# A change to a kernel

A Trainium2 kernel in raw Bass. Each change is traced through the code before it is run; then its result is given, and at the end why.

## The inputs

From the reference program:

~~~python
D_MODEL = 1024
BATCH = 1
SEQ = 128
DEPTH = 2
DEC_BATCH = 1
DEC_SEQ = 512
PAST_LEN = 256
GRID_W = 64
GLA_HEADS = 4
GLA_DV = D_MODEL // 8
GLA_DK = GLA_DV // 2
GLA_RANK = 16
GLA_TAU = 16.0
GLA_CHUNK = 32
GMLP_CHUNK = 128
GMLP_CH = 128
GMLP_GROUPS = (D_MODEL // 2) // GMLP_CH
ATTN_HEADS = 8
ATTN_KV_HEADS = 2
ATTN_HEAD_DIM = 64
ATTN_GROUP = ATTN_HEADS // ATTN_KV_HEADS
WINDOW = 128
ATTN_BLOCK = 128
ROPE_BASE = 10000.0
BRANCH_W = D_MODEL // 2
N_BRANCH = 3
N_GROUPS = 4
EXPERTS_PER_GROUP = 4
N_EXPERTS = N_GROUPS * EXPERTS_PER_GROUP
TOP_K_IN_GROUP = 2
EXPERT_FF = D_MODEL // 4
LN_EPS = 1e-5
IN_WIDTHS = (GLA_HEADS * GLA_DK, GLA_HEADS * GLA_DK, GLA_HEADS * GLA_DV, GLA_HEADS * GLA_DV,
             GLA_RANK, GLA_RANK, 2 * GMLP_GROUPS * GMLP_CH,
             ATTN_HEADS * ATTN_HEAD_DIM, ATTN_KV_HEADS * ATTN_HEAD_DIM, ATTN_KV_HEADS * ATTN_HEAD_DIM,
             N_BRANCH * D_MODEL)
IN_COLS = sum(IN_WIDTHS)
F32 = jnp.float32
~~~

The reference program's inputs, by name, type and shape:

~~~text
x_prompt: float32 [1, 128, 1024]
x_sample: float32 [1, 512, 1024]
state_gla: float32 [1, 2, 2, 4, 64, 128]
cache_k: float32 [1, 2, 256, 2, 64]
cache_v: float32 [1, 2, 256, 2, 64]
c: float32 [1, 1024]
c_ctx: float32 [1024]
ada_w: float32 [2, 1024, 6144]
ada_b: float32 [2, 6144]
w_in: float32 [2, 1024, 6432]
gla_gate_w: float32 [2, 2, 16, 256]
gla_gate_b: float32 [2, 2, 256]
gla_norm_g: float32 [2, 512]
gmlp_ln_g: float32 [2, 512]
gmlp_ln_b: float32 [2, 512]
gmlp_ws: float32 [2, 4, 128, 128]
gmlp_bs: float32 [2, 4, 128]
attn_sink: float32 [2, 8]
w_branch: float32 [2, 3, 512, 1024]
w_out: float32 [2, 1024, 1024]
ln1_g: float32 [2, 1024]
ln1_b: float32 [2, 1024]
ln2_g: float32 [2, 1024]
ln2_b: float32 [2, 1024]
router_group_w: float32 [2, 1024, 4]
router_group_b: float32 [2, 4]
router_expert_w: float32 [2, 1024, 16]
router_expert_b: float32 [2, 16]
expert_w_gate: float32 [2, 16, 1024, 256]
expert_w_up: float32 [2, 16, 1024, 256]
expert_w_down: float32 [2, 16, 256, 1024]
~~~

## The kernel

This version passes the check below. Parts that the changes do not touch are left out, as marked.

~~~python
from contextlib import ExitStack
import numpy as np
import concourse.bass as bass
from concourse import mybir
F32, I32, BF16 = mybir.dt.float32, mybir.dt.int32, mybir.dt.bfloat16
ALU, ACT, AXL = mybir.AluOpType, mybir.ActivationFunctionType, mybir.AxisListType
P = 128
D = 1024
KD = D // P
DEPTH = 2
T = 5
TOK = T * P
HALF = TOK // 2
CTX = 256
GRID_W = 64
GLA_H, DK, DV, RANK = 4, 64, 128, 16
PAIRS = GLA_H // 2
GLA_TAU = 16.0
HEADS, KV_HEADS, HD = 8, 2, 64
# ... lines 20 to 26 left out
TILES = 26
BIG = 1e30
C_AQ, C_AK, C_AV, C_AG, C_LR, C_U, C_V, C_CQ, C_CK, C_MG = 0, 256, 512, 1024, 1536, 1568, 2080, 2592, 3104, 3360
V_COND, V_NEXT, V_ADA, V_NORM, V_GB, V_ROWS = 0, 16, 32, 80, 84, 88
UNITS = T * HEADS
MOD_FIRST, MOD_ALL = 8, 24
RING = 6
BLK = 2048
# ... lines 35 to 42 stand in the diff
    jobs, blocks = [], []
    def job(eng, *key):
        jobs.append((key, eng))
    def block(name, last):
        blocks.append((name, last))
# ... lines 48 to 58 left out
    for c in range(4):
        job("D", "z", c)
        name, col = ("vtok", C_V) if c < 2 else ("av", C_AV)
# ... lines 62 to 85 left out
    for c in range(5):
        if c < 4:
            job("A", "ktok", c)
        if c:
            job("D", "kv", c - 1)
    for p in range(PAIRS):
        for t in range(T + 1):
            if t < T:
                job("D", "gs", p, t)
                if rot_beside(p, t) is not None:
# ... lines 96 to 110 stand in the diff
                if q % 2 == 0:
                    block(("mg", half, n, q // 2), ("gate", half, n, q + 1))
                    block(("wb", half, n, q // 2), ("proj", half, n, q + 1))
                job("A", "gate", half, n, q)
                job("D", "proj", half, n, q)
                b = mod_beside(12 * half + 4 * n + q)
# ... lines 117 to 145 left out
    moved = {}
# ... lines 147 to 150 left out
        moved[key] = (eng, count[eng])
    assert len(blocks) % RING == 0
    return jobs, number, moved, blocks, moe_block
JOBS, NUMBER, MOVED, BLOCKS, MOE_BLOCK = build_tables()
# ... lines 155 to 161 stand in the diff
    _at += _width
CONST_W = _at
def const_tile():
    c = np.zeros((P, CONST_W), np.float32)
    r, q = np.arange(P)[:, None], np.arange(P)[None, :]
    def put(name, values):
        at, width = CONST[name]
        c[:, at:at + width] = values
    put("ident", r == q)
# ... lines 171 to 177 stand in the diff
        for i in range(quarter):
            swap[base + quarter + i, base + i] = -1.0
            swap[base + i, base + quarter + i] = 1.0
    put("swap", swap)
    freq = np.power(np.float32(10000.0), -np.arange(quarter, dtype=np.float32) / np.float32(quarter)).astype(np.float32)
    tok = np.arange(4 * P)
    row, col = (tok // GRID_W).astype(np.float32), (tok % GRID_W).astype(np.float32)
# ... lines 185 to 199 left out
def build_program(nc, A):
    with ExitStack() as ctx:
        def sb(name, width, dt=F32, parts=P):
            return ctx.enter_context(nc.sbuf_tensor(name, [parts, width], dt))
        per_layer = []
        def sem(name):
            per_layer.append(ctx.enter_context(nc.semaphore(name)))
            return per_layer[-1]
        const = sb("const", CONST_W)
        hT = sb("hT", KD * TOK)
        ring = sb("ring", RING * BLK)
        br = sb("br", 12 * TOK)
        mg = sb("mg", KD * TOK)
        xr = sb("xr", T * D)
        ar = sb("ar", 11904)
        vst = sb("vst", P)
# ... lines 216 to 222 stand in the diff
        sink = sb("sink", 2 * HEADS)
        rw = sb("rw", KD * LOGITS)
        rb = sb("rb", LOGITS)
# ... lines 226 to 232 stand in the diff
        ident = cst("ident")
        eps = cst("eps")
        h3 = hT[:, :].rearrange("p (k t) -> p k t", k=KD)
        br3 = br[:, :].rearrange("p (k t) -> p k t", k=12)
        mg3 = mg[:, :].rearrange("p (k t) -> p k t", k=KD)
        x3 = xr[:, :].rearrange("p (t d) -> p t d", t=T)
        av = xr[:, 0:2560].rearrange("p (t c) -> p t c", t=T)
# ... lines 240 to 242 left out
        late_rows = [xr[0:2, D * i:D * (i + 1)] for i in range(3)] + [small[0:2, :]]
        lng = br[:, 5120:5632]
# ... lines 245 to 253 stand in the diff
        ktok = [ar[:, 4480 + 640 * i:5120 + 640 * i] for i in range(2)]
        kvt = ar[:, 5760:7040].rearrange("p (t c) -> p t c", t=T)
        kT = ar[:, 7040:8320].rearrange("p (g t) -> p g t", g=KV_HEADS)
        kcT = ar[:, 8320:8832].rearrange("p (g t) -> p g t", g=KV_HEADS)
        ckn = ar[:, 8832:9088].rearrange("p (a c) -> p a c", a=2)
        cvn = ar[:, 9088:9344].rearrange("p (a c) -> p a c", a=2)
        lr = ar[:, 9344:9984]
# ... lines 261 to 270 left out
        R = {}
        at = 8448
        for name, width in (("lg", T * LOGITS), ("ge", 20), ("G", 20), ("gx", 20), ("gm", 5), ("gs", 5), ("gp", 5),
                            ("es", 20), ("e2", 20), ("E1", 20), ("E2", 20), ("m1", 5), ("m2", 5), ("dq", 5),
                            ("w1", 5), ("w2", 5), ("big", 80), ("M1", 80), ("M2", 80), ("M", 80), ("rk", 96),
                            ("cmp", 80), ("nt", 16), ("end", 16), ("base", 16), ("pos", 10), ("ex", TILES + 1),
                            ("exc", TILES * NE), ("pairs", TILES // 2)):
# ... lines 278 to 293 left out
        PS = ctx.enter_context(nc.psum_tensor("PS", [P, 4, 1024], F32))
        x_in = A["x"]
# ... lines 296 to 303 stand in the diff
        act_step, dve_step = sem("act_step"), sem("dve_step")
        acc_ready = sem("acc_ready")
        abs_done, softplus, decay_ready, exp_ready, qk_ready = (
            sem(n) for n in ("abs_done", "softplus", "decay_ready", "exp_ready", "qk_ready"))
# ... lines 308 to 314 stand in the diff
        gexp_in, gexp = sem("gexp_in"), sem("gexp")
        silu_ready = sem("silu_ready")
        xg_in = [sem(f"xg_in{i}") for i in range(2)]
        y_stored = [sem(f"y_stored{i}") for i in range(2)]
        yg_in = [[sem(f"yg_in{t}{w}") for w in range(2)] for t in range(T)]
        experts_done = sem("experts_done")
        x2_last = sem("x2_last")
        x2_scaled, places_ready = sem("x2_scaled"), sem("places_ready")
        mod_stored, mod_rows_in = sem("mod_stored"), sem("mod_rows_in")
        first_scaled, rs_ready, x_norm = sem("first_scaled"), sem("rs_ready"), sem("x_norm")
        yg_used, x2_done, out_stored, kv_out = sem("yg_used"), sem("x2_done"), sem("out_stored"), sem("kv_out")
        start_moved, start_filled, start_acc, start_step, cond_ready = (
            ctx.enter_context(nc.semaphore(n)) for n in ("start_moved", "start_filled", "start_acc", "start_step", "cond_ready"))
        start_landed = [ctx.enter_context(nc.semaphore(f"start_landed{i}")) for i in range(RING)]
# ... lines 329 to 331 left out
        def wait_filled(eng, key, more=0):
            eng.wait_ge(filled, NUMBER[key] + 1 + more)
            return slot(key)
        def wait_moved(eng, key, more=0):
            who, n = MOVED[key]
            eng.wait_ge(MOVED_SEM[who], n + more)
        def wait_slot(pe, key):
            n = NUMBER[key]
            if n >= 4:
                wait_moved(pe, JOBS[n - 4][0])
            return slot(key)
# ... lines 343 to 349 left out
        def tok2(ap):
            return ap.rearrange("p (h t) -> p h t", h=2)
# ... lines 352 to 358 stand in the diff
            def __call__(self, instruction):
                self.n += 1
                instruction.then_inc(self.semaphore, 1)
                self.eng.wait_ge(self.semaphore, self.n)
# ... lines 363 to 383 left out
        with nc.Block() as block:
            @block.scalar
            def _(act):
                at, width = 0, P + 3
                act.dma_start(const[:, at:width], A["const"][:, at:width]).then_inc(start_in, 16)
# ... lines 389 to 400 left out
                    sp.dma_start(ring[:, b % RING * BLK:(b % RING + 1) * BLK].rearrange("p (k c) -> p k c", k=KD),
                                 A["ada_w"][0, :, 256 * b:256 * (b + 1)].rearrange("(k p) c -> p k c", p=P)).then_inc(start_landed[b % RING], 16)
# ... lines 403 to 409 stand in the diff
            @block.tensor
            def _(pe):
                pe.wait_ge(start_in, 16 * 4)
                nc.tensor.transpose(PS[:, 0, 0:V_ADA], vst[0:V_ADA, :], ident[0:V_ADA, 0:V_ADA])\
# ... lines 414 to 432 left out
            def _(dve):
# ... lines 434 to 448 left out
                nc.vector.tensor_scalar(mod[:, 16:32], mod[:, 16:32], 1.0, None, ALU.add).then_inc(start_moved, 1)
        with nc.Fori(0, DEPTH) as l:
            with nc.Block() as block:
                next_layer = (l + 1) % DEPTH
                def block_source(l, name):
                    kind = name[0]
# ... lines 455 to 458 left out
                    if kind == "wb":
                        col = 512 * name[1] + 256 * name[3]
                        return A["w_branch"][l, name[2], :, col:col + 256].rearrange("(k p) c -> p k c", p=P)
                    if kind == "mg":
                        col = C_MG + name[2] * D + 512 * name[1] + 256 * name[3]
# ... lines 464 to 531 left out
                    yield rb[:, 0:NG], A["router_group_b"][l, :].partition_broadcast(P)
                    yield rb[:, NG:LOGITS], A["router_expert_b"][l, :].partition_broadcast(P)
# ... lines 534 to 542 stand in the diff
                        pool.dma_start(dst, src).then_inc(router_in, 16)
# ... lines 544 to 552 stand in the diff
                    for c in range(4):
                        wait_moved(pool, ("kv", c))
                        pool.dma_start(A["new_state"][l, c // 2, 2 * (c % 2):2 * (c % 2) + 2, :, :].rearrange("h k v -> (h k) v"),
                                       t1[:, c, 0, :]).then_inc(kv_out, 16)
                    pool.wait_ge(kv_out, 16 * 6)
# ... lines 558 to 561 left out
                    wait_filled(pool, ("pv", UNITS // 2 - 1))
# ... lines 563 to 565 left out
                    pool.wait_ge(x_copied, 16)
# ... lines 567 to 574 left out
                    pool.wait_ge(zeroed, 16)
# ... lines 576 to 590 left out
                    for t in range(T - 1):
# ... lines 592 to 595 left out
                        nc.gpsimd.tensor_tensor(x, x, bcA[:, 3, :], ALU.add).then_inc(x2_done, 1)
# ... lines 597 to 601 left out
                def _(pe):
                    def mm(out, lhsT, rhs, start, stop):
                        return nc.tensor.matmul(out, lhsT, rhs, start=start, stop=stop, skip_group_check=True)
                    def turn(out, in_):
                        n = in_.shape[0]
                        return nc.tensor.transpose(out, in_, ident[0:n, 0:n])
                    def feature_major(key, w, rhs3, cols, k0=0):
                        ps = wait_slot(pe, key)
                        k_n = w.shape[1]
                        m = cols.stop - cols.start
                        for h in range(2):
                            for k in range(k_n):
                                last = mm(ps[0:m, 512 * h:512 * h + HALF], w[:, k, cols], rhs3[:, k0 + k, HALF * h:HALF * (h + 1)],
                                          k == 0, k == k_n - 1)
                        last.then_inc(filled, 1)
                    def token_major(key, w, lhs3, t):
# ... lines 618 to 621 left out
                        last.then_inc(filled, 1)
                    def view(ap, k):
                        return ap.rearrange("p (k c) -> p k c", k=k)
                    pe.wait_ge(x_in_sem, 16)
                    pe.wait_ge(const_in, 16)
                    for k in range(KD):
                        ps = wait_slot(pe, ("hT", k))
                        for t in range(T):
                            last = turn(ps[:, P * t:P * (t + 1)], x3[:, t, P * k:P * (k + 1)])
                        last.then_inc(filled, 1)
                    pe.wait_ge(vectors_in, 16 * 4)
                    ps = wait_slot(pe, ("vec",))
                    turn(ps[:, 0:V_ROWS], vst[0:V_ROWS, :]).then_inc(filled, 1)
# ... lines 635 to 652 stand in the diff
                        for t in range(T):
                            token_major((name, c % 2, t), w, h3, t)
                    for name, col in (("ag", C_AG), ("u", C_U), ("cq", C_CQ)):
                        for c in range(4):
                            if c % 2 == 0:
                                w = view(wait_block(pe, ("win", col + P * c, 256)), KD)
# ... lines 659 to 666 left out
                    last.then_inc(filled, 1)
                    ps = wait_slot(pe, ("kcT",))
# ... lines 669 to 673 left out
                    last.then_inc(filled, 1)
                    for g in range(KV_HEADS):
                        wait_moved(pe, ("ckv", T - 1))
                        ps = wait_slot(pe, ("kT", g))
# ... lines 678 to 681 left out
                        last.then_inc(filled, 1)
                    def swapped(c):
                        wait_moved(pe, ("cq", c) if c < 4 else ("kT", c - 4))
                        ps = wait_slot(pe, ("rot", c))
                        src = br3[:, 8 + c, P:TOK] if c < 4 else kT[:, c - 4, P:TOK]
                        mm(ps[:, 0:4 * P], cst("swap"), src, True, True).then_inc(filled, 1)
                    pe.wait_ge(vn_ready, 1)
                    wait_moved(pe, ("wsT",))
                    for g in range(4):
# ... lines 691 to 693 left out
                        last.then_inc(filled, 1)
                    pe.wait_ge(qk_ready, 4)
                    for c in range(5):
                        if c < 4:
# ... lines 698 to 700 left out
                            last.then_inc(filled, 1)
                        if c:
                            wait_moved(pe, ("ktok", c - 1))
                            ps = wait_slot(pe, ("kv", c - 1))
                            for t in range(T):
                                for j in range(2):
                                    head = 2 * ((c - 1) % 2) + j
                                    last = mm(ps[64 * j:64 * j + 64, P * t:P * (t + 1)],
                                              ktok[(c - 1) % 2][:, P * t + 64 * j:P * t + 64 * j + 64],
                                              av[:, t, DV * head:DV * (head + 1)], True, True)
                            last.then_inc(filled, 1)
                    for p in range(PAIRS):
# ... lines 713 to 720 stand in the diff
                                                  mg3[rows, 2 * d + p, P * t:P * (t + 1)], True, True)
                                last.then_inc(filled, 1)
# ... lines 723 to 726 left out
                            if t:
                                u = t - 1
                                wait_moved(pe, ("gs", p, u))
# ... lines 730 to 742 stand in the diff
                        pe.wait_ge(square_ready, h + 1)
                        ps = wait_slot(pe, ("ms", h))
                        for half in range(2):
                            last = mm(ps[:, 512 * half:512 * half + HALF], cst("ones"), sq[h % 2][:, HALF * half:HALF * (half + 1)],
                                      True, True)
# ... lines 748 to 796 stand in the diff
                        pe.wait_ge(acc_ready, m + 1)
                        if b < MOD_FIRST:
                            last = column_sums(ps, acc[b % 2])
                        else:
                            for c in range(2):
                                mm(ps[0:2, 0:256], cst("pick")[:, c:c + 2], acc[b % 2][:, 256 * c:256 * (c + 1)], c == 0, False)
# ... lines 803 to 805 left out
                        last.then_inc(filled, 1)
                    pe.wait_ge(bra_ready, GLA_H)
                    pe.wait_ge(brb_ready, 4)
                    wait_moved(pe, ("pv", UNITS // 2 - 1))
                    for half in range(2):
                        for n in range(3):
                            for q in range(4):
                                if q % 2 == 0:
                                    w = view(wait_block(pe, ("mg", half, n, q // 2)), KD)
                                    wb = view(wait_block(pe, ("wb", half, n, q // 2))[:, 0:4 * 256], 4)
# ... lines 816 to 820 left out
                    def router_product(t):
# ... lines 822 to 826 left out
                        last.then_inc(filled, 1)
                    pe.wait_ge(router_in, 16 * 4)
                    w = [view(wait_block(pe, ("wout", cb)), KD) for cb in range(4)]
                    for t in range(T + 2):
                        for cb in range(4 if t < T else 0):
# ... lines 832 to 834 left out
                            last.then_inc(filled, 1)
# ... lines 836 to 874 left out
                    def rows_turned(j, n):
# ... lines 876 to 879 left out
                        last.then_inc(filled, 1)
                    def hidden_turned(j, n):
# ... lines 882 to 885 left out
                        last.then_inc(filled, 1)
# ... lines 887 to 908 left out
                def _(act):
                    step = Steps(act, act_step)
                    def f(out, in_, func, **kw):
                        return nc.scalar.activation(out, in_, func, **kw)
                    def moved(instruction):
                        instruction.then_inc(act_moved, 1)
                    for dst, src in vector_loads(l):
                        act.dma_start(dst, src).then_inc(vectors_in, 16)
                    def root(t, before):
                        act.wait_ge(var_ready, before + t + 1)
                        f(st[:, 40 + t:41 + t], st[:, 13 + 2 * t:14 + 2 * t], ACT.Sqrt, bias=eps).then_inc(std_ready, 1)
                    for k in range(1, KD, 2):
                        ps = wait_filled(act, ("hT", k))
# ... lines 922 to 928 stand in the diff
                    wait_moved(act, ("vec",))
                    for c in range(4):
# ... lines 931 to 933 left out
                        f(tok2(bufA), ps2(ps), ACT.Abs, bias=vec[:, V_GB + c:V_GB + c + 1]).then_inc(abs_done, 1)
                        act.wait_ge(abs_done, c + 1)
                        step(f(bufA, bufA, ACT.Exp, scale=-1.0))
                        f(bufA, bufA, ACT.Ln, bias=1.0).then_inc(softplus, 1)
# ... lines 938 to 944 left out
                        f(er[:, 15 * c:15 * c + 15], er[:, 15 * c:15 * c + 15], ACT.Exp, scale=1.0 / GLA_TAU).then_inc(exp_ready, 1)
# ... lines 946 to 949 left out
                    f(st[:, 40:45], st[:, 12:22].rearrange("p (t v) -> p t v", v=2)[:, :, 1], ACT.Sqrt, bias=eps).then_inc(std_ready, 1)
# ... lines 951 to 955 left out
                    ps = wait_filled(act, ("kcT",))
# ... lines 957 to 970 left out
                    def head_roots(heads):
                        for h in heads:
                            ps = wait_filled(act, ("ms", h))
                            step(f(tok2(sq[h % 2]), ps2(ps), ACT.Ln, scale=1.0 / DV, bias=eps))
                        for h in heads:
                            moved(f(sq[h % 2], sq[h % 2], ACT.Exp, scale=-0.5))
                    wait_moved(act, ("o", PAIRS - 1, T - 1))
# ... lines 978 to 1004 stand in the diff
                            for q in range(4):
                                ps = wait_filled(act, ("gate", half, n, q))
                                if m >= 2:
                                    before = divmod(m - 2, 12)
                                    wait_moved(act, ("proj", before[0], before[1] // 4, before[1] % 4))
# ... lines 1010 to 1025 left out
                    f(R["ge"], R["ge"], ACT.Exp).then_inc(gexp, 1)
                    act.wait_ge(gexp_in, 2)
                    f(R["dq"], R["dq"], ACT.Exp).then_inc(gexp, 1)
# ... lines 1029 to 1034 left out
                    def rows_stored(s, more, stores, tile):
# ... lines 1036 to 1039 left out
                        act.dma_start(rows[bass.ds(P * tile, P), :], ys[s % 2]).then_inc(y_stored[s % 2], 16)
# ... lines 1041 to 1075 left out
                def _(dve):
                    step = Steps(dve, dve_step)
                    V = nc.vector
                    def moved(instruction):
                        instruction.then_inc(dve_moved, 1)
                    def bc(ap, shape):
                        return ap.to_broadcast(shape)
                    def tt(out, a, b, op):
                        return V.tensor_tensor(out, a, b, op)
                    def stats(x, t, width):
                        parts = width // 512
# ... lines 1087 to 1100 left out
                    def modulation(b):
# ... lines 1102 to 1105 left out
                        vector, at = b // 4 - 2, 256 * (b % 4)
# ... lines 1107 to 1175 left out
                    for g in range(4):
                        ps = wait_filled(dve, ("mix", g))
                        bias = bc(bsb[:, P * g:P * (g + 1)].unsqueeze(1), [P, T, P])
# ... lines 1179 to 1181 left out
                        tt(br3[:, 4 + g, :], br3[:, 4 + g, :], tmp5, ALU.mult).then_inc(brb_ready, 1)
# ... lines 1183 to 1212 left out
                    def head_gated(h):
                        wait_moved(dve, ("ms", h))
                        wait_moved(dve, ("ag", h))
# ... lines 1216 to 1242 stand in the diff
                    m = 0
                    for half in range(2):
                        for n in range(3):
                            for q in range(4):
# ... lines 1247 to 1249 left out
                                ps = wait_filled(dve, ("proj", half, n, q))
                                wait_moved(dve, ("gate", half, n, q))
                                if n == 0:
                                    moved(tt(out, ps2(ps), tok2(sig[m % 2]), ALU.mult))
                                else:
                                    moved(tt(tok2(gtmp), ps2(ps), tok2(sig[m % 2]), ALU.mult))
                                    wait_moved(dve, ("proj", half, n, q))
                                    last = tt(out, out, tok2(gtmp), ALU.add)
                                    if n == 2:
                                        last.then_inc(merged, 1)
                                        dve.wait_ge(merged, 4 * half + q + 1)
# ... lines 1261 to 1376 left out
                            step(V.scalar_tensor_tensor(out=out, in0=yg[t][1], scalar=R["w2"][:, t:t + 1], in1=out,
                                                        op0=ALU.mult, op1=ALU.add))
# ... lines 1379 to 1393 left out
def launch_arrays(nc, arrays):
    A = {}
    for name, a in arrays.items():
        A[name] = nc.dram_tensor(f"in_{name}_dram", a.shape, mybir.dt.from_np(a.dtype), kind="ExternalInput").ap()
    for name, shape in _OUTS:
        A[name] = nc.dram_tensor(f"out_{name}_dram", shape, F32, kind="ExternalOutput").ap()
    A["mod_rows"] = nc.dram_tensor("mod_rows", (4, 2, D), F32, kind="Internal").ap()
    A["rows"] = nc.dram_tensor("rows", ((TILES + 1) * P, D), F32, kind="Internal").ap()
# ... lines 1402 to 1407 left out
    arrays["const"] = const_tile()
# ... lines 1409 to 1413 left out
~~~

## The check

Each version is built for the chip and then run in the instruction-level simulator with its race detector on. The run must end, and the outputs must be finite and agree with the reference within bounds. A version can fail by a data race, a semaphore race, a deadlock, NaN or inf, wrong values, a read of memory that it has not written, or a refusal by the build. The simulator fills memory that was never written with NaN and refuses most reads of bytes that still belong to an earlier tile.

## Change 1, to the kernel above

~~~diff
--- before.py
+++ after.py
@@ -35,8 +35,12 @@
 def rot_beside(p, t):
     c = 3 * p + t - 1
     return c if 1 <= t <= 3 else None
-def heads_beside(i):
-    return {3: (0, 1), 9: (2, 3)}.get(i, ())
+def heads_beside(u):
+    return {2: (0, 1), 5: (2, 3)}.get(u, ())
+def key_tiles(n):
+    local = [("new", m) for m in ([0] if n == 0 else range(max(1, n - 1), min(4, n + 1) + 1))]
+    cached = [] if n == 0 else [("old", 0), ("old", 1)]
+    return local + cached if n == 1 else cached + local
 def mod_beside(m):
     return (MOD_FIRST + m) % MOD_ALL
 def build_tables():
@@ -96,15 +100,17 @@
                     job("D", "rot", rot_beside(p, t))
             if t:
                 job("A", "o", p, t - 1)
-    for i in range(UNITS + 3):
-        for h in heads_beside(i):
+    for u in range(UNITS // 2 + 2):
+        for h in heads_beside(u):
             job("A", "ms", h)
-        if i < UNITS:
-            job("A", "s", i)
-        if 2 <= i < UNITS + 2:
-            job("A", "pT", i - 2)
-        if i >= 4 and i % 2 == 0:
-            job("D", "pv", (i - 4) // 2)
+        for i in (2 * u, 2 * u + 1):
+            if i < UNITS:
+                job("D", "s", i)
+        for i in (2 * u - 2, 2 * u - 1):
+            if 0 <= i < UNITS:
+                job("A", "pT", i)
+        if u >= 2:
+            job("D", "pv", u - 2)
     for half in range(2):
         for n in range(3):
             for q in range(4):
@@ -155,7 +161,7 @@
 BLOCK_NO = {name: n for n, (name, _) in enumerate(BLOCKS)}
 PER_TILE = 4
 CONST, _at = {}, 0
-for _name, _width in (("ident", P), ("pick", 3), ("ones", P), ("before", P), ("gla_mask", 2 * P), ("att_mask", 2 * P), ("swap", P),
+for _name, _width in (("ident", P), ("pick", 3), ("ones", P), ("before", P), ("gla_mask", 2 * P), ("att_mask", 7 * P), ("swap", P),
                       ("cos", 4 * P), ("sin", 4 * P), ("run", TOK), ("eps", 1), ("over", 5), ("first", 4),
                       ("tile", TILES)):
     CONST[_name] = (_at, _width)
@@ -171,7 +177,8 @@
     put("ones", 1.0)
     put("before", r < q)
     put("gla_mask", np.concatenate([r <= q, r >= q], 1))
-    put("att_mask", np.where(np.concatenate([q >= r, q <= r], 1), 0.0, -BIG))
+    off = np.zeros((P, 2 * P), bool)
+    put("att_mask", np.where(np.concatenate([off, q < r, off[:, 0:P], q > r, off], 1), -BIG, 0.0))
     quarter = HD // 4
     swap = np.zeros((P, P), np.float32)
     for base in range(0, P, 2 * quarter):
@@ -216,7 +223,7 @@
         vec = sb("vec", V_ROWS)
         mod = sb("mod", 32)
         cs = sb("cs", 16)
-        w2 = sb("w2", 512, parts=32)
+        w2 = sb("w2", 512)
         small = sb("small", 8 * P)
         wsT = small[:, 0:4 * P]
         bsb = small[:, 4 * P:8 * P]
@@ -226,7 +233,6 @@
         st = sb("st", 64)
         er = sb("er", 4 * 15)
         sm = sb("sm", 16)
-        zero = sb("zero", D // 2)
         def cst(name, parts=P):
             at, width = CONST[name]
             return const[0:parts, at:at + width]
@@ -245,9 +251,8 @@
         lnb = br[:, 5632:6144]
         aqk = ar[:, 0:2560].rearrange("p (c t) -> p c t", c=4)
         t1 = ar[:, 0:2560].rearrange("p (c t v) -> p c t v", c=4, t=T)
-        pbuf = [ar[:, 640 * i:640 * (i + 1)] for i in range(3)]
-        pTbuf = [ar[:, 1920 + 640 * i:2560 + 640 * i] for i in range(4)]
-        diag = [ar[:, 4480 + P * i:4480 + P * (i + 1)] for i in range(3)]
+        pbuf = [ar[:, 641 * i:641 * (i + 1)] for i in range(4)]
+        pTbuf = [ar[:, 2564 + 640 * i:3204 + 640 * i] for i in range(4)]
         bufA, bufM, bufB = (ar[:, 2560 + 640 * i:3200 + 640 * i] for i in range(3))
         gsb = [ar[:, 2560 + 512 * i:3072 + 512 * i] for i in range(2)]
         tmp5 = ar[:, 3584:4224]
@@ -296,8 +301,8 @@
         y_out = A["y"]
         mod_rows = A["mod_rows"]
         rows = A["rows"]
-        start_in, const_in, x_in_sem, x_copied, w2_zero, zeroed, zero_set = (
-            ctx.enter_context(nc.semaphore(n)) for n in ("start_in", "const_in", "x_in", "x_copied", "w2_zero", "zeroed", "zero_set"))
+        start_in, const_in, x_in_sem, x_copied, w2_zero, zeroed = (
+            ctx.enter_context(nc.semaphore(n)) for n in ("start_in", "const_in", "x_in", "x_copied", "w2_zero", "zeroed"))
         filled, act_moved, dve_moved = sem("filled"), sem("act_moved"), sem("dve_moved")
         landed = [sem(f"landed{i}") for i in range(RING)]
         vectors_in, gates_in, mixer_in, router_in = (sem(n) for n in ("vectors_in", "gates_in", "mixer_in", "router_in"))
@@ -308,7 +313,7 @@
         var_ready, std_ready, vn_ready = sem("var_ready"), sem("std_ready"), sem("vn_ready")
         rope_ready, states_in, square_ready, bra_ready = (
             sem(n) for n in ("rope_ready", "states_in", "square_ready", "bra_ready"))
-        negmax, esink, p_ready = sem("negmax"), sem("esink"), sem("p_ready")
+        exp_done, p_ready = sem("exp_done"), sem("p_ready")
         merged, brb_ready, x_back, ln_rows = sem("merged"), sem("brb_ready"), sem("x_back"), sem("ln_rows")
         x1_done, h2_ready, masks_ready, route_ready, scattered = (
             sem(n) for n in ("x1_done", "h2_ready", "masks_ready", "route_ready", "scattered"))
@@ -352,7 +357,10 @@
         def ps2(ps):
             return ps.rearrange("p (h t) -> p h t", h=2)[:, :, 0:HALF]
         def keys_of(n):
-            return P if n == 0 else CTX + (2 if n in (1, 4) else 3) * P
+            return P * len(key_tiles(n))
+        def mask_of(n):
+            at = CONST["att_mask"][0] + (3 * P if n == 1 else 0)
+            return const[:, at:at + keys_of(n)]
         class Steps:
             def __init__(self, eng, semaphore):
                 self.eng, self.semaphore, self.n = eng, semaphore, 0
@@ -403,7 +411,6 @@
             @block.gpsimd
             def _(pool):
                 pool.memset(w2[:, :], 0.0).then_inc(w2_zero, 1)
-                pool.memset(zero[:, :], 0.0).then_inc(zero_set, 1)
                 pool.wait_ge(start_landed[3], 16)
                 pool.dma_start(x3, x_in.rearrange("(t p) d -> p t d", p=P)).then_inc(x_in_sem, 16)
                 pool.dma_start(const[:, P + 3:CONST_W], A["const"][:, P + 3:CONST_W]).then_inc(const_in, 16)
@@ -534,9 +541,10 @@
                 @block.gpsimd
                 def _(pool):
                     pool.wait_ge(w2_zero, 1)
-                    for d in range(2):
-                        pool.dma_start(w2[RANK * d:RANK * (d + 1), 256 * d:256 * (d + 1)], A["gla_gate_w"][l, d, :, :])\
-                            .then_inc(gates_in, 16)
+                    for h in range(2):
+                        for d in range(2):
+                            pool.dma_start(w2[64 * h + RANK * d:64 * h + RANK * (d + 1), 256 * d:256 * (d + 1)], A["gla_gate_w"][l, d, :, :])\
+                                .then_inc(gates_in, 16)
                     for dst, src in mixer_loads(l):
                         pool.dma_start(dst, src).then_inc(mixer_in, 16)
                     for dst, src in router_loads(l):
@@ -544,9 +552,9 @@
                     with pool.If(l < 1):
                         pool.dma_start(y_out, x_in).then_inc(x_copied, 16)
                         wait_filled(pool, ("kT", 0))
-                        pool.wait_ge(zero_set, 1)
-                        pool.dma_start(rows.rearrange("(p n) (k c) -> p (n k) c", p=P, k=2),
-                                       zero[:, :].unsqueeze(1).to_broadcast([P, (TILES + 1) * 2, D // 2])).then_inc(zeroed, 16)
+                        pool.wait_ge(const_in, 16)
+                        pool.dma_start(rows.rearrange("(p n) (k c) -> p (n k) c", p=P, k=4),
+                                       cst("att_mask")[:, 0:2 * P].unsqueeze(1).to_broadcast([P, (TILES + 1) * 4, 2 * P])).then_inc(zeroed, 16)
                     wait_moved(pool, ("ckv", 0))
                     pool.dma_start(A["new_k"][l, :, :], kvt[:, 0, 0:P]).then_inc(kv_out, 16)
                     pool.dma_start(A["new_v"][l, :, :], kvt[:, 0, P:2 * P]).then_inc(kv_out, 16)
@@ -635,18 +643,22 @@
                     for k in range(KD):
                         wait_moved(pe, ("hT", k))
                     w = view(wait_block(pe, ("win", C_LR, 32))[:, 0:32 * KD], KD)
-                    feature_major(("lr",), w, h3, slice(0, 32))
+                    ps = wait_slot(pe, ("lr",))
+                    for k in range(KD):
+                        for h in range(2):
+                            last = mm(ps[64 * h:64 * h + 32, 0:HALF], w[:, k, :], h3[:, k, HALF * h:HALF * (h + 1)], k == 0, k == KD - 1)
+                    last.then_inc(filled, 1)
                     for name, col in (("aq", C_AQ), ("ak", C_AK)):
                         w = view(wait_block(pe, ("win", col, 256)), KD)
                         for c in range(2):
                             feature_major((name, c), w, h3, slice(P * c, P * (c + 1)))
                     wait_moved(pe, ("lr",))
-                    pe.wait_ge(gates_in, 16 * 2)
+                    pe.wait_ge(gates_in, 16 * 4)
                     for c in range(4):
                         ps = wait_slot(pe, ("z", c))
                         for h in range(2):
-                            last = mm(ps[:, 512 * h:512 * h + HALF], w2[0:32, P * c:P * (c + 1)], lr[0:32, HALF * h:HALF * (h + 1)],
-                                      True, True)
+                            rank = slice(64 * h, 64 * h + 32)
+                            last = mm(ps[:, 512 * h:512 * h + HALF], w2[rank, P * c:P * (c + 1)], lr[rank, 0:HALF], True, True)
                         last.then_inc(filled, 1)
                         name, col = ("vtok", C_V) if c < 2 else ("av", C_AV)
                         w = view(wait_block(pe, ("win", col + 256 * (c % 2), 256)), KD)
@@ -713,8 +725,8 @@
                         for t in range(T + 1):
                             if t < T:
                                 ps = wait_slot(pe, ("gs", p, t))
-                                for j in range(2):
-                                    for d in range(2):
+                                for d in range(2):
+                                    for j in range(2):
                                         rows = slice(64 * j, 64 * j + 64)
                                         last = mm(ps[:, 512 * j + P * d:512 * j + P * (d + 1)],
                                                   mg3[rows, 4 + 2 * d + p, P * t:P * (t + 1)],
@@ -730,13 +742,13 @@
                                 ps = wait_slot(pe, ("o", p, u))
                                 for j in range(2):
                                     head = 2 * p + j
-                                    out = ps[:, 512 * j:512 * j + P]
                                     for d in range(2):
-                                        last = mm(out, av[:, u, DV * head:DV * (head + 1)],
+                                        last = mm(ps[:, 512 * j:512 * j + P], av[:, u, DV * head:DV * (head + 1)],
                                                   gsb[u % 2][:, P * (2 * j + d):P * (2 * j + d + 1)], d == 0, d == 1 and u == 0)
-                                    for d in range(2 if u else 0):
+                                for d in range(2 if u else 0):
+                                    for j in range(2):
                                         rows = slice(64 * j, 64 * j + 64)
-                                        last = mm(out, t1[rows, 2 * d + p, u, :], mg3[rows, 2 * d + p, P * u:P * (u + 1)],
+                                        last = mm(ps[:, 512 * j:512 * j + P], t1[rows, 2 * d + p, u, :], mg3[rows, 2 * d + p, P * u:P * (u + 1)],
                                                   False, d == 1)
                                 last.then_inc(filled, 1)
                     def head_squares(h):
@@ -748,49 +760,46 @@
                         last.then_inc(filled, 1)
                     pe.wait_ge(rope_ready, 6)
                     wait_moved(pe, ("kcT",))
-                    def local_tiles(n):
-                        return [0] if n == 0 else list(range(max(1, n - 1), min(4, n + 1) + 1))
-                    for i in range(UNITS + 3):
-                        for head in heads_beside(i):
+                    for u in range(UNITS // 2 + 2):
+                        for head in heads_beside(u):
                             head_squares(head)
-                        if i < UNITS:
-                            n, h = divmod(i, HEADS)
-                            g, rows = h // 4, slice(64 * (h % 2), 64 * (h % 2) + 64)
-                            ps = wait_slot(pe, ("s", i))
-                            q = br3[rows, 8 + h // 2, P * n:P * (n + 1)]
-                            if n == 0:
-                                last = mm(ps[:, 0:P], q, kT[rows, g, 0:P], True, True)
-                            else:
-                                mm(ps[:, 0:CTX], q, kcT[rows, g, :], True, True)
-                                col = CTX
-                                for m in local_tiles(n):
-                                    last = mm(ps[:, col:col + P], q, kT[rows, g, P * m:P * (m + 1)], True, m == n)
-                                    if m != n:
-                                        which = 0 if m < n else 1
-                                        last = mm(ps[:, col:col + P], ident, cst("att_mask")[:, P * which:P * (which + 1)], False, True)
-                                    col += P
-                            last.then_inc(filled, 1)
-                        if 2 <= i < UNITS + 2:
-                            u = i - 2
-                            n = u // HEADS
-                            tiles = (0 if n == 0 else 2) + len(local_tiles(n))
-                            pe.wait_ge(p_ready, u + 1)
-                            ps = wait_slot(pe, ("pT", u))
-                            for m in range(tiles):
-                                last = mm(ps[:, P * m:P * (m + 1)], pbuf[u % 3][:, P * m:P * (m + 1)], diag[u % 3], True, True)
-                            last.then_inc(filled, 1)
-                        if i >= 4 and i % 2 == 0:
-                            m = (i - 4) // 2
+                        if u < UNITS // 2:
+                            n, pair = divmod(u, HEADS // 2)
+                            g = pair // 2
+                            both = [wait_slot(pe, ("s", 2 * u + j)) for j in range(2)]
+                            runs = []
+                            for a, (kind, m) in enumerate(key_tiles(n)):
+                                if a % 2 == 0:
+                                    runs.append([P * a, kind, m, 0])
+                                elif kind != runs[-1][1]:
+                                    raise AssertionError(n)
+                                runs[-1][3] += P
+                            for col, kind, m, width in runs:
+                                for j in range(2):
+                                    half = slice(64 * j, 64 * j + 64)
+                                    keys = kT[half, g, P * m:P * m + width] if kind == "new" else kcT[half, g, P * m:P * m + width]
+                                    last = mm(both[j][:, col:col + width], br3[half, 8 + pair, P * n:P * (n + 1)], keys, True, True)
+                                    if col == runs[-1][0]:
+                                        last.then_inc(filled, 1)
+                        for i in (2 * u - 2, 2 * u - 1):
+                            if 0 <= i < UNITS:
+                                pe.wait_ge(p_ready, i + 1)
+                                ps = wait_slot(pe, ("pT", i))
+                                for m in range(len(key_tiles(i // HEADS))):
+                                    last = turn(ps[:, P * m:P * (m + 1)], pbuf[i % 4][:, P * m:P * (m + 1)])
+                                last.then_inc(filled, 1)
+                        if u >= 2:
+                            m = u - 2
                             n, pair = divmod(m, HEADS // 2)
+                            g = pair // 2
                             wait_moved(pe, ("pT", 2 * m + 1))
                             ps = wait_slot(pe, ("pv", m))
-                            for j in range(2):
-                                g = (2 * pair + j) // 4
-                                values = [] if n == 0 else [cvn[:, a, HD * g:HD * (g + 1)] for a in range(2)]
-                                values += [kvt[:, a, P + HD * g:P + HD * (g + 1)] for a in local_tiles(n)]
-                                for a, v in enumerate(values):
+                            tiles = key_tiles(n)
+                            for a, (kind, t) in enumerate(tiles):
+                                v = kvt[:, t, P + HD * g:P + HD * (g + 1)] if kind == "new" else cvn[:, t, HD * g:HD * (g + 1)]
+                                for j in range(2):
                                     last = mm(ps[64 * j:64 * j + 64, 0:P], v, pTbuf[(2 * m + j) % 4][:, P * a:P * (a + 1)],
-                                              a == 0, a == len(values) - 1)
+                                              a == 0, a == len(tiles) - 1)
                             last.then_inc(filled, 1)
                     def modulation(m, b):
                         ps = wait_slot(pe, ("mod", b))
@@ -922,7 +931,8 @@
                         f(h3[:, k, 0:P], ps[:, 0:P], ACT.Identity, scale=mod3[:, 8 + k, 1:2], bias=mod3[:, k, 1:2])
                         moved(f(h3[:, k, P:TOK], ps[:, P:TOK], ACT.Identity, scale=mod3[:, 8 + k, 0:1], bias=mod3[:, k, 0:1]))
                     ps = wait_filled(act, ("lr",))
-                    moved(f(tok2(lr[0:32, :]), ps2(ps)[0:32], ACT.Copy))
+                    f(lr[0:32, 0:HALF], ps[0:32, 0:HALF], ACT.Copy)
+                    moved(f(lr[64:96, 0:HALF], ps[64:96, 0:HALF], ACT.Copy))
                     for c in range(2):
                         ps = wait_filled(act, ("aq", c))
                         moved(f(tok2(aqk[:, c, :]), ps2(ps), ACT.Copy, scale=DK ** -0.5))
@@ -978,27 +988,24 @@
                     head_square(0)
                     head_square(1)
                     act.wait_ge(kv_out, 16 * 6)
-                    for i in range(UNITS + 2):
-                        head_roots(heads_beside(i))
-                        for head in heads_beside(i + 1):
+                    for u in range(UNITS // 2 + 1):
+                        head_roots(heads_beside(u))
+                        for head in heads_beside(u + 1):
                             if head >= 2:
                                 head_square(head)
-                        if i < UNITS:
-                            n, h = divmod(i, HEADS)
-                            ps = wait_filled(act, ("s", i))
-                            act.wait_ge(negmax, i + 1)
-                            if i >= 3:
-                                wait_filled(act, ("pT", i - 3))
-                            nm, rsum, es = (sm[:, 3 * a + i % 3:3 * a + i % 3 + 1] for a in range(3))
-                            moved(f(pbuf[i % 3][:, 0:keys_of(n)], ps[:, 0:keys_of(n)], ACT.Exp, scale=HD ** -0.5, bias=nm, accum_out=rsum))
-                            f(es, sink[:, h:h + 1], ACT.Exp, bias=nm).then_inc(esink, 1)
-                        if i >= 2:
-                            u = i - 2
-                            n = u // HEADS
-                            ps = wait_filled(act, ("pT", u))
-                            if u >= 4:
-                                wait_filled(act, ("pv", (u - 4) // 2))
-                            moved(f(pTbuf[u % 4][:, 0:keys_of(n)], ps[:, 0:keys_of(n)], ACT.Copy))
+                        for i in (2 * u, 2 * u + 1):
+                            if i < UNITS:
+                                keys = keys_of(i // HEADS) + 1
+                                wait_moved(act, ("s", i))
+                                f(pbuf[i % 4][:, 0:keys], pbuf[i % 4][:, 0:keys], ACT.Exp, scale=-1.0, bias=sm[:, i % 4:i % 4 + 1],
+                                  accum_out=sm[:, 4 + i % 4:5 + i % 4]).then_inc(exp_done, 1)
+                        for i in (2 * u - 2, 2 * u - 1):
+                            if 0 <= i < UNITS:
+                                keys = keys_of(i // HEADS)
+                                ps = wait_filled(act, ("pT", i))
+                                if i >= 4:
+                                    wait_filled(act, ("pv", (i - 4) // 2))
+                                moved(f(pTbuf[i % 4][:, 0:keys], ps[:, 0:keys], ACT.Copy))
                     m = 0
                     for half in range(2):
                         for n in range(3):
@@ -1216,27 +1223,28 @@
                         step(V.scalar_tensor_tensor(out=oT[:, h, :], in0=oT[:, h, :], scalar=vec[:, V_NORM + h:V_NORM + h + 1],
                                                        in1=sq[h % 2], op0=ALU.mult, op1=ALU.mult))
                         tt(br3[:, h, :], br3[:, h, :], oT[:, h, :], ALU.mult).then_inc(bra_ready, 1)
-                    for i in range(UNITS + 3):
-                        if i < UNITS:
+                    for u in range(UNITS // 2 + 2):
+                        both = [i for i in (2 * u, 2 * u + 1) if i < UNITS]
+                        for i in both:
                             n, h = divmod(i, HEADS)
+                            keys = keys_of(n)
                             ps = wait_filled(dve, ("s", i))
-                            if i >= 3:
-                                dve.wait_ge(esink, i - 2)
-                            step(V.tensor_reduce(sm[:, 9 + i % 2:10 + i % 2], ps[:, 0:keys_of(n)], AXL.X, ALU.max))
-                            V.tensor_scalar(sm[:, i % 3:i % 3 + 1], sm[:, 9 + i % 2:10 + i % 2], -(HD ** -0.5), sink[:, HEADS + h:HEADS + h + 1],
-                                            ALU.mult, ALU.min).then_inc(negmax, 1)
-                        if 1 <= i <= UNITS:
-                            u = i - 1
-                            dve.wait_ge(esink, u + 1)
-                            step(tt(sm[:, 11:12], sm[:, 3 + u % 3:4 + u % 3], sm[:, 6 + u % 3:7 + u % 3], ALU.add))
-                            step(V.reciprocal(sm[:, 12:13], sm[:, 11:12]))
-                            if u >= 3:
-                                wait_filled(dve, ("pT", u - 3))
-                            V.tensor_scalar(diag[u % 3], ident, sm[:, 12:13], None, ALU.mult).then_inc(p_ready, 1)
-                        for head in heads_beside(i - 1):
+                            if i >= 4:
+                                wait_filled(dve, ("pT", i - 4))
+                            own = sink[:, HEADS + h:HEADS + h + 1]
+                            V.tensor_copy(pbuf[i % 4][:, keys:keys + 1], own)
+                            moved(V.tensor_tensor_reduce(out=pbuf[i % 4][:, 0:keys], in0=ps[:, 0:keys], in1=mask_of(n), scale=-(HD ** -0.5),
+                                                         scalar=own, op0=ALU.add, op1=ALU.min, accum_out=sm[:, i % 4:i % 4 + 1]))
+                        for i in both:
+                            keys = keys_of(i // HEADS)
+                            dve.wait_ge(exp_done, i + 1)
+                            step(V.reciprocal(sm[:, 8 + i % 4:9 + i % 4], sm[:, 4 + i % 4:5 + i % 4]))
+                            V.tensor_scalar(pbuf[i % 4][:, 0:keys], pbuf[i % 4][:, 0:keys], sm[:, 8 + i % 4:9 + i % 4], None, ALU.mult)\
+                                .then_inc(p_ready, 1)
+                        for head in heads_beside(u):
                             head_gated(head)
-                        if i >= 4 and i % 2 == 0:
-                            m = (i - 4) // 2
+                        if u >= 2:
+                            m = u - 2
                             n, pair = divmod(m, HEADS // 2)
                             ps = wait_filled(dve, ("pv", m))
                             moved(V.tensor_copy(br3[:, 8 + pair, P * n:P * (n + 1)], ps[:, 0:P]))
~~~

### Trace

1. Hunks in order.
- `heads_beside(u)`, `key_tiles(n)`: when norm heads run, and the key order.
- Job table: `s` goes from ACT to DVE; pairs per `u`.
- `att_mask` from 2P to 7P, with new contents.
- `w2` on 128 partitions; `zero` removed.
- `pbuf` 4 x 641, `pTbuf` at 2564, `diag` gone.
- Semaphores `zero_set`, `negmax`, `esink` out; `exp_done` in.
- `mask_of`; start memset removed.
- Four gate DMAs; rows are cleared from `att_mask`.
- `lr` and `z` split by halves on partitions 0 and 64.
- `gs`, `o` loops reordered.
- PE, ACT and DVE attention loops rewritten.

2. Tiles and masks. n=0: new0. n=1: new1, new2, old0, old1. n=2: old0, old1, new1, new2, new3. n=3: old0, old1, new2, new3, new4. n=4: old0, old1, new3, new4. The mask holds off, off, q<r, off, q>r, off, off = 7P. n=1 starts at 3P: off, q>r, off, off. n=2 takes 0..640: cached clear, q<r on new1, clear on new2, q>r on new3. n=4 takes 512: q<r on new3. The old code kept q>=r for m<n and q<=r for m>n, so the masked sets agree.

3. Space, in fp32 columns. `const` is 128+3+128+128+256+896+128+512+512+640+1+5+4+26 = 3367. With hT 5120, ring 12288, br 7680, mg 5120, xr 5120, ar 11904, vst 128 the sum is 50727. vec 88, mod 32, cs 16, w2 512, small 1024, sink 16, rw 160, rb 20 (LOGITS is the 4+16 router outputs), st 64, er 60, sm 16 add 2008. The printed tensors total 52735 columns = 210,940 bytes. The Trainium skill's SBUF page leaves about 208 KiB, 212,992 bytes. Net growth is 512 bytes, with about 1,900 left beside the printed tensors; small alignment of about twenty tensors likely fits.

4. Row clearing. `"(p n) (k c) -> p (n k) c"` with k=4 gives 27*4 = 108 by 256, equal to the broadcast shape. Columns 0:2P of the mask are zeros. `pool.wait_ge(const_in, 16)` covers the load, and nothing writes `const` later.

5. Gates. `pool.memset(w2[:, :], 0.0)` precedes the DMAs through `w2_zero`. Rows 0:16, 16:32, 64:80, 80:96 are filled, and PE waits 64 = 4 DMAs. `lr` accumulates into partitions 0:32 and 64:96 of one bank, with interleaved starts at k=0. Could the second start clear the first group's bits? The Trainium skill's PSUM page puts clearing per bank and 32-partition quadrant; these are quadrants 0 and 2, so no. ACT reads both and writes `lr[0:32]` and `lr[64:96]`; the second copy carries the increment, and ACT is FIFO. `z` uses K=32 at row 0 into bank 0 and row 64 into bank 1 of the slot, so different row tiles never share a bank.

6. `gs`: bank j gets only row half j; every product is a lone start, so clearing bits loses nothing. `o`: bank j opens at d==0, adds d=1, then adds the state products, no start between. The final stop is at d==1. Both orders keep their sums.

7. `s`. Runs for n=2: columns 0..256 old, 256..512 new1-2, 512..640 new3; none crosses a bank, and kinds agree within each pair, so the assertion is silent (n=1: new, old; n=4: old, new). j=0 and j=1 write different slots. On the last run j=0 increments `filled`, then j=1, which is job order. n=0 has one run of 128.

8. Slots. A steady `u` has jobs s, s, pT, pT, pv. s(2u) needs s(2u-1) moved; s(2u+1) needs pT(2u-4); pT(2u-2) needs pT(2u-3); pT(2u-1) needs pv(u-3); pv(u-2) needs s(2u). All come from work that PE issued earlier. At u=2, ms0 needs s2, ms1 s3, s4 pT0, s5 pT1, pT2 ms0. At u=5, ms2 needs s9, ms3 pT6, s10 pT7, s11 pv2. ACT squares heads 2 and 3 at u=4 after DVE gated heads 0 and 1 at u=2. Last trips: ACT u=20 moves pT38, 39; PE and DVE u=21 do pv19. Moved orders: DVE s, s, pv; ACT ms, ms, pT, pT; both equal the table. No cycle is found.

9. Arithmetic. DVE writes -(1/8)(s+mask) and takes the minimum with `own`, the negated sink by the old code's use. Column `keys` holds -sink. ACT forms exp(-x+min), so the row sum includes the sink. Masked values are about 1.25e29, and exp gives 0. Operands: one PSUM input, one SBUF input. The reading of `scale` as applied after op0 is the operation's meaning; the Trainium skill does not say, and a small doubt stays.

10. Buffers. DVE overwrites `pbuf[i % 4]` after pT(i-4) filled: i=4 waits pT0, which PE issued at u=1. The `tensor_copy` of the sink column has no increment, but the following reduce on the same FIFO queue has. `sm[4+i%4]` is rewritten by ACT only after s(i) moved, behind DVE's reciprocal of i-4. `exp_done` i+1 and `p_ready` i+1 each have one incrementing engine. pTbuf i waits pv (i-4)//2. Transposes write 128-column pieces, 512..640 in the second bank. `pv` keeps j on partition halves, so its starts do not disturb each other.

11. First writes in `ar`. `pbuf` 0..2564 overlaps `t1` and four columns of `gsb[0]`; `pTbuf` ends at 5124, over `ktok`. PE reads of all three precede s0 in PE order. `t1[:, c, 0, :]` is also read by the `new_state` DMAs. ACT waits `kv_out` 96, but now DVE writes `pbuf[0]` first, with no such wait printed. Is it ordered? Pool waits `kv_out` 96 and then runs left-out lines 558 to 561; `states_in` is declared, and the decode state must enter before the `o` products for u>=1 that PE finishes before s0. If DVE's scan waits `states_in` issued after that pool wait, the order is transitive. Those lines are left out, so the printed text neither proves nor refutes it. Views in 261 to 270 are left out as well.

12. DVE reads `att_mask` with no own wait on `const_in`; PE waited on it before any `s` filled, which closes it.

13. Weighing. No certain fault appears in masks, slots, banks or counts. The riskiest new access is DVE's first write of `pbuf[0]` over `t1`, closed for PE by `wait_filled(dve, ("s", i))` and for the DMAs most likely by pool's `kv_out` wait ahead of the state load. The forecast is a pass, with a data race as the main alternative.

Verdict before the run: it passes the check (chance of passing: 77 in 100).

### Result

The version failed with a data race.

~~~text
RaceCondition: Single-core race (core 0)
WRITE(ar) without proper synchronization with prior op READ(ar) that updates kv_out to 48, but this WRITE only waited on kv_out >= 0. The prior op is SDMA packets on SWDGE queue 0 (qPoolDynamic) engines 0,1,2,3,4,5,6,7,8,9,10,11,12,13,14,15 (#23 on engine 0).
Prior Instruction I-963 :  PL DMACopy wait:S[dve_moved]>=27 out=[dt.float32@out_new_state_dram_set:R[Pool_tmp_904][[128, 128], [1, 128]], R64[Pool_bcreg1_lo:Pool_bcreg1_hi]] in=[dt.float32@ar_set:[[11904, 128], [1, 128]], R64[Pool_bcreg1_lo:Pool_bcreg1_hi]] queue=qPoolDynamic mode=Copy oob_is_err=True cce_op=AluOpType.bypass single_packet=False ant_dge_precooked=False  update:S[kv_out]+=16
Current Instruction I-4861 : DVE TENSOR_TENSOR_REDUCE_ADD_MIN out=[dt.float32@ar_set:[[11904, 128], [1, 128]], dt.float32@sm_set:[[16, 128], [1, 1]]] in=[dt.float32@PS_set+1024:[[4096, 128], [1, 128]], dt.float32@const_set+643:[[3367, 128], [1, 128]], dt.float32@sink_set+8:[[16, 128], [1, 1]], -0.125] isa_opcode=174 verify=True op_name=TENSOR_TENSOR_REDUCE_ADD_MIN rd1_en=True subdim=0 shape=CustomDveShape.TTSS imm2=0.0 row=1 perf_max=0 stateful=False 
~~~

## Trying a fix

Step 11 found it: `kv_out` to 48 is the third DMA, the `new_state` read of `t1[:, 0, 0, :]`, and the DVE reduce into `pbuf[0]` overwrites those 128 columns. DVE needs all six increments before its loop; one wait there covers every `pbuf`.

~~~diff
--- before.py
+++ after.py
@@ -1224,4 +1224,5 @@
                                                        in1=sq[h % 2], op0=ALU.mult, op1=ALU.mult))
                         tt(br3[:, h, :], br3[:, h, :], oT[:, h, :], ALU.mult).then_inc(bra_ready, 1)
+                    dve.wait_ge(kv_out, 16 * 6)
                     for u in range(UNITS // 2 + 2):
                         both = [i for i in (2 * u, 2 * u + 1) if i < UNITS]
~~~

The wait counts both cache stores and all four state stores, so every DMA read of `t1` ends before DVE writes `pbuf`. The printed pool waits before those stores need only `kT` filled and the `ckv` and `kv` moves, all earlier than this loop, so no cycle appears. No space or other count changes. A second race in left-out views, or a wrong value from the new reduction, is the remaining risk. Chance of passing: 84 in 100.

The patched version passed the check.

The pass confirms that the wait on DVE orders the stores ahead of the first `pbuf` write; no chip ran the patched version. It cures the fault. It holds back only DVE's copies and reduces for s(0) and s(1), because DVE's next step waits for `exp_done`, which ACT signals only after its own `kv_out` wait. "need only `kT` filled and the `ckv` and `kv` moves" is false: Pool also has `pool.wait_ge(w2_zero, 1)` and, for l<1, `pool.wait_ge(const_in, 16)`. ACT's own wait is now redundant, though harmless.

## Why change 1 failed

The race detector's rule decides: a write must be ordered after a DMA's read of the same bytes. Before the change ACT wrote `pbuf` first, behind its own wait for all six stores. Of `pbuf`, `pTbuf` and `diag`, DVE wrote only `diag`, at 4480.

A chip has the same gap. A store's completion semaphore is what tells DVE that its read is over, so without that wait a late store could put negated, scaled attention scores into `new_state`. Whether timing exposes this was not run.

The trace in hindsight. Step 11 found the right pair and asked the right question, then let it go. It noted "ACT waits `kv_out` 96, but now DVE writes `pbuf[0]` first, with no such wait printed", yet supposed a chain through Pool's wait, the decode state load and `states_in`. No printed line makes that chain, and the message refutes it. Step 13 turned the supposition into "for the DMAs most likely by pool's `kv_out` wait".

The printed code argued against this. The passing kernel kept an explicit `kv_out` wait on the engine that first wrote `pbuf`, and the change moved the writer without the wait. The `filled` wait for s(0) covers PE's reads of `t1`, not a DMA's, and ACT's wait cannot help, because ACT's Exp itself waits for DVE's s(0).

The recounts in steps 3, 7 and 8 hold: 3367, 52735 columns for the printed tensors, and the slot predecessors.

To carry over. When a change moves the first write of a reused buffer to another engine, check that every wait guarding the old writer, above all one on a store DMA still reading those bytes, now stands ahead of the new writer. A chain of semaphores counts as that guard only if each link is found.
